# A change to a kernel

A Trainium2 kernel in Tile. Each change is traced through the code before it is run; then its result is given, and at the end why.

## The inputs

From the reference program:

~~~python
D_MODEL = 1024
BATCH = 1
SEQ = 2048
DEPTH = 1
CHUNK = 64
Q_BLOCK = 128
EPS = 1e-6
D_MIX = D_MODEL
M_HEADS = 4
M_WIDTH = D_MIX // 2
M_HEAD_DIM = M_WIDTH // M_HEADS
CONV_WIDTH = 4
A_HEADS = 4
A_WIDTH = D_MIX - M_WIDTH
A_HEAD_DIM = A_WIDTH // A_HEADS
A_QK_DIM = A_HEAD_DIM // 2
IN_SIZES = (2 * M_WIDTH, M_WIDTH, M_WIDTH, M_HEADS, M_HEADS, A_WIDTH, A_WIDTH, A_WIDTH)
IN_COLS = sum(IN_SIZES)
IN_SPLITS = tuple(int(s) for s in np.cumsum(IN_SIZES)[:-1])
N_GROUPS = 4
EXPERTS_PER_GROUP = 8
N_EXPERTS = N_GROUPS * EXPERTS_PER_GROUP
TOP_K = 2
D_EXPERT = D_MODEL // 2
MOE_BLOCK = 256
kernel_name = 'hymba_mlstm_diffattn_hmoe_block'
_drawn_inputs = setup_inputs
def setup_inputs(seed: int = 0) -> dict:
    key = jax.random.key(seed)
    ks = jax.random.split(key, 24)
    nrm = jax.random.normal
    f32 = jnp.float32
    L = DEPTH
    gain = lambda k, n: 1.0 + 0.01 * nrm(k, (L, n), f32)
    return {
        'x': nrm(ks[0], (BATCH, SEQ, D_MODEL), f32),
        'norm1_w': gain(ks[1], D_MODEL),
        'w_in': nrm(ks[2], (L, D_MODEL, IN_COLS), f32) * D_MODEL ** -0.5,
        'b_igate': 0.1 * nrm(ks[3], (L, M_HEADS), f32),
        'b_fgate': jnp.linspace(3.0, 6.0, M_HEADS, dtype=f32)[None, :] + 0.1 * nrm(ks[4], (L, M_HEADS), f32),
        'conv_w': nrm(ks[5], (L, CONV_WIDTH, 2 * M_WIDTH), f32) * CONV_WIDTH ** -0.5,
        'conv_b': 0.01 * nrm(ks[6], (L, 2 * M_WIDTH), f32),
        'm_norm_w': gain(ks[7], M_HEAD_DIM),
        'q_norm_w': gain(ks[8], A_QK_DIM),
        'k_norm_w': gain(ks[9], A_QK_DIM),
        'lambda_q1': 0.1 * nrm(ks[10], (L, A_QK_DIM), f32),
        'lambda_k1': 0.1 * nrm(ks[11], (L, A_QK_DIM), f32),
        'lambda_q2': 0.1 * nrm(ks[12], (L, A_QK_DIM), f32),
        'lambda_k2': 0.1 * nrm(ks[13], (L, A_QK_DIM), f32),
        'a_norm_w': gain(ks[14], A_HEAD_DIM),
        'w_out': nrm(ks[15], (L, D_MIX, D_MODEL), f32) * D_MIX ** -0.5,
        'norm2_w': gain(ks[16], D_MODEL),
        'w_group': nrm(ks[17], (L, D_MODEL, N_GROUPS), f32) * D_MODEL ** -0.5,
        'b_group': 0.01 * nrm(ks[18], (L, N_GROUPS), f32),
        'w_expert': nrm(ks[19], (L, D_MODEL, N_EXPERTS), f32) * D_MODEL ** -0.5,
        'b_expert': 0.01 * nrm(ks[20], (L, N_EXPERTS), f32),
        'w_gate': nrm(ks[21], (L, N_EXPERTS, D_MODEL, D_EXPERT), f32) * D_MODEL ** -0.5,
        'w_up': nrm(ks[22], (L, N_EXPERTS, D_MODEL, D_EXPERT), f32) * D_MODEL ** -0.5,
        'w_down': nrm(ks[23], (L, N_EXPERTS, D_EXPERT, D_MODEL), f32) * D_EXPERT ** -0.5,
    }
def setup_inputs(seed=0):
    import zlib
    import numpy as np
    out = dict(_drawn_inputs(seed))
    spreads = {}
    factors = {'b_igate': 64.0,
     'conv_b': 4.506,
     'm_norm_w': 3.869,
     'q_norm_w': 5.106,
     'k_norm_w': 4.231,
     'lambda_q1': 5.857,
     'a_norm_w': 4.498,
     'norm2_w': 3.208,
     'b_group': 5.835,
     'b_expert': 4.807}
    for name, (base, spread) in spreads.items():
        noise = np.random.default_rng([zlib.crc32(name.encode()), seed]).standard_normal(out[name].shape)
        drawn = base * np.exp(spread * noise) if base else spread * noise
        out[name] = __import__('jax').numpy.asarray(drawn.astype(out[name].dtype))
    for name, factor in factors.items():
        out[name] = (out[name] * factor).astype(out[name].dtype)
    return out
~~~

## The kernel

This version passes the check below. Parts that the changes do not touch are left out, as marked.

~~~python
import math
import concourse.bass as bass
import concourse.tile as tile
from concourse import mybir
from concourse.bass import ds
F32 = mybir.dt.float32
F32R = mybir.dt.float32r
BF16 = mybir.dt.bfloat16
I32 = mybir.dt.int32
U32 = mybir.dt.uint32
AF = mybir.ActivationFunctionType
OP = mybir.AluOpType
# ... lines 13 to 16 left out
P = 128
NB = S // P
DC = D // P
# ... lines 20 to 53 left out
M, Q = P // 2, P // 4
NEG = -1e30
def block_kernel(tc, a, out):
# ... lines 57 to 91 left out
    with tc.tile_pool(name="const", bufs=1) as cp, tc.tile_pool(name="dram", bufs=1, space=DRAM) as dp:
# ... lines 93 to 200 left out
        with tc.tile_pool(name="wa", bufs=1) as wap, tc.tile_pool(name="sa", bufs=2) as sx, \
                tc.tile_pool(name="pa", bufs=1, space=PSUM) as pp:
# ... lines 203 to 320 left out
        sp = rr.__enter__()
# ... lines 322 to 731 left out
        def load(slot, j, wg, wu, wd, queue=nc.sync):
# ... lines 733 to 766 left out
        with tc.tile_pool(name="oo", bufs=2, reuse_waits="tile") as sp, \
                tc.tile_pool(name="po", bufs=1, space=PSUM, reuse_waits="tile") as pp:
# ... lines 769 to 816 left out
            before = sp.tile([P, P], BF16, name="before", bufs=1)
# ... lines 818 to 933 left out
                at = sp.tile([P, NE], F32, name="at")
# ... lines 935 to 977 left out
                    if i + 1 < NB and d in (4, 6):
                        turn_block(i + 1, d // 2 - 2)
                if i < NB - 1:
                    finish_block(i, py)
            i = NB - 1
            finish_half(i, py, 0)
            for d in range(DC):
                part(d, 1)
                if d == 0:
                    route_b(i - 1)
                if d == 4:
                    turn_x2(i, 0)
                if d == 6:
                    logits(i, 0, 4)
            finish_half(i, py, 1)
            turn_x2(i, 1)
            logits(i, 4, DC)
            route_a(i)
            normed(i)
            route_b(i)
            t3 = sp.tile([NE, 3, NE], F32, name="t3", bufs=1)
            V.scalar_tensor_tensor(t3, cnt[:NE, None, :].to_broadcast([NE, 3, NE]), float(HEAVY), m3, op0=OP.is_gt, op1=OP.mult)
            oc = sp.tile([NE, 8], F32, name="oc", bufs=1)
            V.tensor_reduce(oc[:, 0:3], t3, axis=AX.X, op=OP.add)
            taken, total, mine, rest, ka, kb, key, rank = (oc[:, j:j + 1] for j in range(8))
            V.tensor_scalar(rest, total, -1.0, float(NE - FIXED), op0=OP.mult, op1=OP.add)
            V.tensor_scalar(kb, taken, pcol[:, 1:2], total, op0=OP.subtract, op1=OP.mult)
            V.tensor_scalar(ka, taken, LEAD, rest, op0=OP.add, op1=OP.mult)
            V.tensor_scalar(ka, ka, kb, mine, op0=OP.add, op1=OP.mult)
            V.tensor_scalar(key, ka, kb, pcol[:, 2:3], op0=OP.subtract, op1=OP.add)
            o1 = sp.tile([NE, NE], F32, name="o1", bufs=1)
            V.tensor_scalar(o1, ident[:NE, :NE], key, None, op0=OP.mult)
            kr = pp.tile([P, 2, NE], F32, name="prk")
            T.matmul(kr[:NE, 0, :], ones32, o1, start=True, stop=True)
            V.tensor_scalar(o1, kr[:NE, 0, :], key, None, op0=OP.is_lt)
            V.tensor_reduce(rank, o1, axis=AX.X, op=OP.add)
            V.tensor_scalar(o1, io32[:NE], rank, None, op0=OP.is_equal)
            V.tensor_tensor(t3[:, 0, :], cnt[:NE], m3[:, 2, :], OP.mult)
            V.tensor_reduce(ka, t3[:, 0, :], axis=AX.X, op=OP.add)
            kr = pp.tile([P, 2, NE], F32, name="prk")
            T.matmul(kr[:1, 0, :], pcol[:, 0:1], o1, start=True, stop=True)
            T.matmul(kr[:1, 1, :], ka, o1, start=True, stop=True)
            V.tensor_copy(cnti[:, :2 * NE].rearrange("o (k e) -> o k e", k=2), kr[:1])
            mc = sp.tile([1, 1], F32, name="mc")
            V.reduce_max(mc, cnt[0:1, :], axis=AX.X)
            V.tensor_copy(cnti[:, n_of:n_max], cnt[0:1, :])
            V.tensor_copy(cnti[:, n_max:], mc)
        keep.__exit__(None, None, None)
        sched = tc.manual_schedule()
        sched.__enter__()
        with tc.tile_pool(name="mo", bufs=2, reuse_waits="tile") as sp, \
                tc.tile_pool(name="pm", bufs=1, space=PSUM, reuse_waits="tile") as pp:
            R4 += [sp.tile([P, 2048], F32, name=f"R{j}", bufs=1) for j in range(EARLY, RAWS)]
            xg0 = sp.tile([P, D], F32, name="xg0", bufs=1)
            xg1 = sp.tile([P, D], F32, name="xg1", bufs=1)
            yE = sp.tile([P, D], F32, name="yE", bufs=1)
            for t in (xg0, xg1, yE):
                G.memset(t, 0.0)
            IX = {}
            def fetch_slots(i):
                if i < NE:
                    if i < FIXED:
                        eid[i] = i
                    else:
                        eid[i] = nc.values_load(cnti[:1, ids_at + i:ids_at + i + 1], engines=(mybir.EngineType.SP, mybir.EngineType.Activation)[:2 if i < 3 else 1], min_val=0,
                                                max_val=NE - 1, skip_runtime_bounds_check_because="a place's expert")
                    IX[i] = sp.tile([P, 2, 4], F32, name="ix2", bufs=AHEAD + 5)
                    e = eid[i]
                    nc.sync.dma_start(IX[i], tb_d[ds(e * SLOTS, 2 * P), :].rearrange("(k p) c -> p k c", p=P))
            def gather(ix, xg):
                G.indirect_dma_start(out=xg, out_offset=None, in_=h2_d,
                                     in_offset=bass.IndirectOffsetOnAxis(ap=ix[:, 0:1].bitcast(I32), axis=0),
                                     bounds_check=S - 1, oob_is_err=False)
            def new_xT():
                return sp.tile([P, 2, DC, P], F32R, name="xT")
            def turn(xT, xg, hfs=(0, 1)):
                for hf in hfs:
                    pt = pp.tile([P, 4, P], F32, name="pt", bufs=2)
                    for j in range(4):
                        T.transpose(pt[:, j, :], xg[:, (hf * 4 + j) * P:(hf * 4 + j + 1) * P], ident)
# ... lines 1058 to 1065 stand in the diff
                return th
            def new_pgu():
                return [pp.tile([P, 512], F32, name="pgu", bufs=2) for _ in range(2)]
            def new_py():
                return [pp.tile([P, 512], F32, name=f"py{n}", bufs=1) for n in range(2)]
            def new_hT():
                return sp.tile([P, 2, 4, P], F32R, name="hT", bufs=1)
            def ffn1(pgu, xT, d, w):
                wh, wl = (t.rearrange("p (m n) -> p m n", m=2) for t in w)
                for c in range(2):
                    n = slice(c * 256, (c + 1) * 256)
                    for m, (l, r) in enumerate(((0, wh), (0, wl), (1, wh))):
                        T.matmul(pgu[c], xT[:, l, d, :], r[:, :, n], start=d == 0 and m == 0, stop=d == DC - 1 and m == 2)
            def turn_h(th, hT, c):
                pt = pp.tile([P, 4, P], F32, name="pt", bufs=2)
                for j in range(2):
                    T.transpose(pt[:, j, :], th[:, j * P:(j + 1) * P], ident)
                b = slice(c * 2, c * 2 + 2)
                split_h(hT[:, 0, b, :], pt[:, 0:2, :])
                split_l(hT[:, 1, b, :], pt[:, 0:2, :], hT[:, 0, b, :])
            def ffn2(py, hT, f, w):
                wh, wl = w
                for n in range(2):
                    c = slice(n * 512, (n + 1) * 512)
                    for m, (l, r) in enumerate(((0, wh), (0, wl), (1, wh))):
                        T.matmul(py[n], hT[:, l, f, :], r[:, c], start=f == 0 and m == 0, stop=f == 3 and m == 2)
            def emit(py, ix):
                y = sp.tile([P, D], F32, name="y")
                for n in range(2):
                    A.activation(y[:, n * 512:(n + 1) * 512], py[n], AF.Copy, scale=ix[:, 1:2])
                scatter(y, ix)
            def scatter(y, ix):
                G.indirect_dma_start(out=out, out_offset=bass.IndirectOffsetOnAxis(ap=ix[:, 2:3].bitcast(I32), axis=0),
                                     in_=y, in_offset=None, compute_op=OP.add)
            def few_turn_x(m, r0):
                xH = sp.tile([P, DC, M], F32, name="xH", bufs=1)
                for hf in range(2):
                    pt = pp.tile([P, 4, P], F32, name="pt", bufs=2)
                    for j in range(4):
                        T.transpose(pt[:, j, :m], xg1[r0:r0 + m, (hf * 4 + j) * P:(hf * 4 + j + 1) * P],
# ... lines 1106 to 1112 stand in the diff
                    for q in range(P // m):
# ... lines 1114 to 1120 stand in the diff
                A.activation(hH[:, c, :], pt[:, 0, :], AF.Copy)
            def few_ffn2(hH, e, m):
                px = pp.tile([P, 512], F32, name="px", bufs=2)
                n, w = P // m, D * m // P
                for f in range(4):
                    raw = R4[(6 * e + 4 + f // 2) % RAWS][:, f % 2 * 1024:(f % 2 + 1) * 1024]
                    for q in range(n):
# ... lines 1128 to 1140 stand in the diff
                    A.activation(yE[r0:r0 + m, q * w:(q + 1) * w], px[q * m:(q + 1) * m, :w], AF.Copy)
                G.tensor_scalar(yE[r0:r0 + m], yE[r0:r0 + m], IX[e][r0:r0 + m, 1, 1:2], None, op0=OP.mult)
            def few_return(e, m):
                scatter(yE[:m], IX[e][:m, 1])
            engines = [mybir.EngineType.PE, mybir.EngineType.DVE, mybir.EngineType.Activation, mybir.EngineType.Pool]
            why = "counts of 2048 tokens"
            for i in range(AHEAD):
                fetch_slots(i)
            gather(IX[0][:, 0], xg1)
            gather(IX[1][:, 0], xg0)
            for u in range(LOOK):
                ready(u)
            xT = new_xT()
            turn(xT, xg1)
            for t in range(EARLY, RAWS):
                load_next(t, nc.scalar)
            py, hT, th, waiting = None, None, None, None
            for e in range(NE + 1):
                u = first_half(e)
                fetch_slots(e + AHEAD)
                if e < NE:
                    n = nc.values_load(cnti[:1, n_at + e:n_at + e + 1], min_val=0, max_val=S, skip_runtime_bounds_check_because=why)
                    gather(IX[e][:, 1], xg1)
                    xTn = new_xT() if e + 1 < NE else None
                    pgu = new_pgu()
                    for d in range(DC):
                        ffn1(pgu, xT, d, parts((u + d) // 2, d % 2))
                        ready(u + d + LOOK)
                        if d < 2 and e:
                            if d == 0:
                                hT = new_hT()
                            turn_h(th[d], hT, d)
                        if d == 2 and waiting:
                            emit(*waiting)
                        if d in (3, 5) and xTn is not None:
                            turn(xTn, xg0, (d // 4,))
                            if d == 5 and e + 2 < NE:
# ... lines 1178 to 1184 stand in the diff
                    emit(*waiting)
                    hT = new_hT()
                    for d in range(2):
                        turn_h(th[d], hT, d)
                    thn = None
                if e:
                    py = new_py()
                def down(f):
                    if e:
# ... lines 1194 to 1237 stand in the diff
                    xT, th = xTn, thn
            emit(*waiting)
            sched.__exit__(None, None, None)
            n = nc.values_load(cnti[:1, n_max:], min_val=0, max_val=S, skip_runtime_bounds_check_because=why)
            with tc.If(n > 2 * P):
                with tc.For_i(0, NE, 1) as e:
                    ne = nc.values_load(cnti[:1, ds(n_of + e, 1)], min_val=0, max_val=S, skip_runtime_bounds_check_because=why)
                    with tc.If(ne > 2 * P):
                        with tc.For_i(2 * P, ne, P) as s0:
                            ix = sp.tile([P, 4], F32, name="ix")
                            nc.sync.dma_start(ix, tb_d[ds(e * SLOTS + s0, P), :])
                            gather(ix, xg0)
                            w = [a[k][0, ds(e, 1)].rearrange("o k n -> (o k) n") for k in ("w_gate", "w_up", "w_down")]
                            for j in range(6):
                                load(j, j, *w)
                            hT, py, pgu = new_hT(), new_py(), new_pgu()
                            xT = new_xT()
                            turn(xT, xg0)
                            for d in range(DC):
                                split(d // 2, d // 2, d % 2)
                                ffn1(pgu, xT, d, parts(d // 2, d % 2))
                            for c in range(2):
                                turn_h(hidden(pgu[c], 256), hT, c)
                            for f in range(4):
                                split(4 + f // 2, f // 2, f % 2)
                                ffn2(py, hT, f, parts(f // 2, f % 2))
                            emit(py, ix)
        ring_b.__exit__(None, None, None)
        ring_c.__exit__(None, None, None)
        ring_a.__exit__(None, None, None)
_INS = ["x", "norm1_w", "w_in", "b_igate", "b_fgate", "conv_w", "conv_b", "m_norm_w", "q_norm_w", "k_norm_w",
        "lambda_q1", "lambda_k1", "lambda_q2", "lambda_k2", "a_norm_w", "w_out", "norm2_w", "w_group", "b_group",
        "w_expert", "b_expert", "w_gate", "w_up", "w_down"]
def kernel(**inputs):
    import numpy as np
    import concourse.bacc as bacc
    from concourse.bass_utils import run_bass_kernel_spmd
    nc = bacc.Bacc("TRN2", target_bir_lowering=False, num_devices=1)
    arrays, aps = {}, {}
    for name in _INS:
        arr = np.ascontiguousarray(inputs[name])
        arrays[name] = arr
        aps[name] = nc.dram_tensor(name, arr.shape, mybir.dt.from_np(arr.dtype), kind="ExternalInput").ap()
    out = nc.dram_tensor("out", (OROWS, D), F32, kind="ExternalOutput").ap()
    with tile.TileContext(nc) as tc:
        block_kernel(tc, aps, out)
    r = run_bass_kernel_spmd(nc, [arrays], core_ids=[0])
    return r.results[0]["out"][:S].reshape(1, S, D)
~~~

## The check

Each version is built for the chip and then run in the instruction-level simulator with its race detector on. The run must end, and the outputs must be finite and agree with the reference within bounds. A version can fail by a data race, a semaphore race, a deadlock, NaN or inf, wrong values, a read of memory that it has not written, or a refusal by the build. The simulator fills memory that was never written with NaN and refuses most reads of bytes that still belong to an earlier tile. Tile gives a tile its slot at its first write; tiles of one tag take their slots in the order in which the code first writes them, while other ready work may be reordered; a deadlock over slots is found when the kernel is built.

## Change 1, to the kernel above

~~~diff
--- before.py
+++ after.py
@@ -1058,8 +1058,8 @@
                     h = slice(hf * 4, hf * 4 + 4)
                     split_h(xT[:, 0, h, :], pt)
                     split_l(xT[:, 1, h, :], pt, xT[:, 0, h, :])
-            def hidden(pgu, n, tag=None):
-                th = sp.tile([P, n], F32, name=f"th{n}", tag=tag or f"th{n}", bufs=1 if tag else 2)
+            def hidden(pgu, n):
+                th = sp.tile([P, n], F32, name=f"th{n}", tag=f"th{n}")
                 A.activation(th, pgu[:, :n], AF.Tanh, scale=0.5)
                 V.scalar_tensor_tensor(th, th, 1.0, pgu[:, :n], op0=OP.add, op1=OP.mult)
                 V.tensor_tensor(th, pgu[:, n:2 * n], th, OP.mult)
@@ -1106,7 +1106,7 @@
                                     ident[r0:r0 + m, r0:r0 + m])
                     A.activation(xH[:, hf * 4:hf * 4 + 4, :m], pt[:, :, :m], AF.Copy)
                 return xH
-            def few_ffn1(xH, e, m, c, tag=None):
+            def few_ffn1(xH, e, m, c):
                 px = pp.tile([P, 512], F32, name="px", bufs=2)
                 for d in range(DC):
                     w = R4[(6 * e + d // 2) % RAWS][:, d % 2 * 1024:(d % 2 + 1) * 1024].rearrange("p (m n) -> p m n", m=2)
@@ -1114,7 +1114,7 @@
                         h = c * 2 + q
                         T.matmul(px[q * m:(q + 1) * m, :2 * P], xH[:, d, :m], w[:, :, h * P:(h + 1) * P],
                                  start=d == 0, stop=d == DC - 1, skip_group_check=True)
-                return hidden(px, P, tag)
+                return hidden(px, P)
             def few_turn_h(th, hH, c):
                 pt = pp.tile([P, 4, P], F32, name="pt", bufs=2)
                 T.transpose(pt[:, 0, :], th, ident)
@@ -1128,13 +1128,13 @@
                         T.matmul(px[q * m:(q + 1) * m, :w], hH[:, f // n, f % n * m:(f % n + 1) * m],
                                  raw[:, q * w:(q + 1) * w], start=f == 0, stop=f == 3, skip_group_check=True)
                 return px
-            def few_up(e, m, xH, tag=None):
-                return [few_ffn1(xH, e, m, c, tag) for c in range(m // Q)]
-            def few_down(e, m, th):
+            def few_up(e, m, xH):
+                return [few_ffn1(xH, e, m, c) for c in range(m // Q)]
+            def few_turn(th):
                 hH = sp.tile([P, 2, P], F32, name="hH", bufs=1)
                 for c, t in enumerate(th):
                     few_turn_h(t, hH, c)
-                return few_ffn2(hH, e, m)
+                return hH
             def few_emit(e, m, r0, px):
                 w = D * m // P
                 for q in range(P // m):
@@ -1178,7 +1178,7 @@
                                 gather(IX[e + 2][:, 0], xg0)
                         if d in (3, 5) and e:
                             done(e - 1, 4 + d // 4)
-                        if d == 4:
+                        if d == 3:
                             tc.mark_branch_hint_location(f"more{e}", n > P, engines)
                     thn = [hidden(p, 256) for p in pgu]
                 else:
@@ -1194,44 +1194,53 @@
                         v = first_half(e) + (8 if e < NE else 0) + f
                         ffn2(py, hT, f, parts(v // 2, v % 2))
                         ready(v + LOOK)
-                down(0)
-                down(1)
                 if e < NE:
                     with tc.If(n > P, label=f"more{e}", preferred_fallthrough_block=True) as more:
-                        tc.mark_branch_hint_location(f"more{e}b", n > P + Q, engines)
+                        tc.mark_branch_hint_location(f"more{e}b", n <= P + Q, engines)
                         xH = few_turn_x(Q, 0)
-                        down(2)
-                        ta = few_up(e, Q, xH, "thA")
-                        with tc.If(n > P + Q, label=f"more{e}b", preferred_fallthrough_block=True) as many:
-                            tc.mark_branch_hint_location(f"more{e}c", n > P + M, engines)
+                        down(0)
+                        ta = few_up(e, Q, xH)
+                        with tc.If(n <= P + Q, label=f"more{e}b", preferred_fallthrough_block=False) as single:
+                            down(1)
+                            hH = few_turn(ta)
+                            down(2)
+                            few_emit(e, Q, 0, few_ffn2(hH, e, Q))
+                            down(3)
+                            few_return(e, Q)
+                        with single.Else():
+                            tc.mark_branch_hint_location(f"more{e}c", n <= P + M, engines)
                             xH = few_turn_x(Q, Q)
-                            pa = few_down(e, Q, ta)
+                            down(1)
+                            hH = few_turn(ta)
                             tb = few_up(e, Q, xH)
-                            few_emit(e, Q, 0, pa)
-                            down(3)
-                            pb = few_down(e, Q, tb)
-                            with tc.If(n > P + M, label=f"more{e}c", preferred_fallthrough_block=True) as most:
+                            pa = few_ffn2(hH, e, Q)
+                            down(2)
+                            with tc.If(n <= P + M, label=f"more{e}c", preferred_fallthrough_block=False) as double:
+                                few_emit(e, Q, 0, pa)
+                                hH = few_turn(tb)
+                                down(3)
+                                few_emit(e, Q, Q, few_ffn2(hH, e, Q))
+                                few_return(e, M)
+                            with double.Else():
                                 xH = few_turn_x(M, M)
+                                few_emit(e, Q, 0, pa)
+                                hH = few_turn(tb)
+                                pb = few_ffn2(hH, e, Q)
                                 few_emit(e, Q, Q, pb)
-                                few_emit(e, M, M, few_down(e, M, few_up(e, M, xH)))
+                                td=few_up(e, M, xH)
+                                down(3)
+                                few_emit(e, M, M, few_ffn2(few_turn(td), e, M))
                                 few_return(e, P)
-                            with most.Else():
-                                few_emit(e, Q, Q, pb)
-                                few_return(e, M)
-                        with many.Else():
-                            down(3)
-                            few_emit(e, Q, 0, few_down(e, Q, ta))
-                            few_return(e, Q)
                         for j in range(4):
                             done(e, j)
                     with more.Else():
-                        down(2)
-                        down(3)
+                        for f in range(4):
+                            down(f)
                         for j in range(4):
                             done(e, j)
                 else:
-                    down(2)
-                    down(3)
+                    for f in range(4):
+                        down(f)
                 if e:
                     waiting = (py, IX[e - 1][:, 0])
                 if e < NE:
~~~

### Trace

1. The diff, hunk by hunk.
 - `hidden` loses its `tag` argument. Every 128-wide result now uses SBUF tag `th128` with the pool's `bufs=2`; tag `thA` disappears.
 - `few_ffn1` and `few_up` lose the argument too. PSUM tag `px` (2 slots) is unchanged.
 - `few_down` is divided into `few_turn` (SBUF tag `hH`, 1 slot, PSUM tag `pt`) and a separate `few_ffn2`.
 - The hint for `more{e}` moves from `d == 4` to `d == 3`.
 - `down(0)` and `down(1)` move from before the branch into the branches. The two inner conditions are inverted, with the light path first and the heavy path in `Else`. `down`, `few_turn`, `few_ffn2` and `few_emit` are reordered. Buffers: `py0`, `py1`, `hT`, `xH`, `hH`, `px`, `th128`, `yE`, `xg1`.

2. Does each path still do the right work? With P=128, Q=32, M=64:
 - n=130 takes `more`, then `single`: rows 0..31, with `few_return(e, Q)` scattering 32 rows.
 - n=170 fails `n <= 160` and takes `double`: rows 0..31 and 32..63, with `few_return(e, M)`.
 - n=250 fails `n <= 192`: rows 0..31, 32..63, then 64..127, with `few_return(e, P)`.
 - n=160 gave the old `many.Else` and now gives `single`; n=192 gave `most.Else` and now gives `double`. The boundaries agree.

3. Is every `down(f)` issued exactly once per path, in order?
 - `single`: 0, 1, 2, 3.
 - `double`: 0 and 1, then 2 before the inner test, then 3.
 - The innermost `Else`: 0, 1, 2, 3, with 3 after `td`.
 - `more.Else` and e=NE: a loop over four.

 In `ffn2`, start comes only at f=0, m=0 and stop at f=3, m=2, so each path has one complete group per `py` bank. The `px` and `pt` matmuls between them write other live tiles, hence other banks, and cannot clear the `has_written` bits of `py`; the Trainium skill's PSUM page limits that clear to one bank and the written quadrants. At e=0 `down` does nothing.

4. Do `th128`'s two slots suffice without `thA`? On the heaviest path the tiles are `ta`, `tb`, `td[0]`, `td[1]`. `ta` is read by `few_turn(ta)` in `single` and in `single.Else`; both stand before `tb` is written. `tb` is read by `few_turn(tb)` in `double` and in `double.Else`; both stand before `td`. Even if a release needs the accessors of both branches, none stands after the next claimant in the code. The old order put the four-tile path first, with another reader of `ta` later in `many.Else`; the inversion removes that. No cycle.

5. `px`, two slots. The sequence on the heaviest path:
 - `ta`'s px is read by `hidden`.
 - `tb`'s px is read by `hidden`.
 - `pa` is held until `few_emit(e, Q, 0, pa)`, which both inner branches issue before any further `px`. In `double` the following `few_ffn2` therefore needs one slot, and `tb`'s is free.
 - In `double.Else`, `pb` is taken after `pa` is emitted and is itself emitted before `td`'s two; the final one follows the `hidden` reads.

 At most two are live, so this closes.

6. `hH` and `xH`, one slot each. In `single.Else`, `few_turn(ta)` fills `hH` and `few_ffn2(hH, e, Q)` reads it before either branch calls `few_turn(tb)`. In the last branch `few_ffn2` for `tb` precedes `few_turn(td)`. Each `xH` is consumed by `few_up` before the next `few_turn_x`: Q at 0, Q at 32, then M at 64. For `td`, M//Q = 2 tiles feed c=0 and c=1, the two halves of `hH`. For Q tiles only c=0 is written, and `few_ffn2` reads `f // 4 = 0` with columns up to 128. No unwritten half is read.

7. `yE` and the return. Every `few_return` follows the emits of all its rows. In `single` only `down(3)` lies between, and it does not touch `yE`. `done(e, j)` for the raw weights still follows all `few_ffn1` reads, and raw blocks 4 and 5 are still released by `done(e - 1, ...)` in the next trip.

8. The moved `down(0)` makes the first write of `py` fall inside a branch. Is a slot available? The old `py` is read by `emit(*waiting)` at d=2 of the same trip, before the branch, so there is no slot deadlock. At e=1 `waiting` is None and the slots are fresh.

9. Is the reuse ordered in both branches? In `more` the first matmul must wait for ScalarE's read of the old `py`. In `more.Else` the first matmul needs the same wait, and the textually first writer is in the other branch. The old code took the slot before the branch, so this access is new. ScalarE is FIFO per the Trainium skill, so any later ScalarE result that TensorE awaits would cover it; whether such a wait exists depends on `LOOK` and the split engines, which are left out. Tile derives the dependencies and generates the waits, and nothing printed shows them dropped in an `Else`. This stays a residual risk without a printed failing line.

10. `ready(v + LOOK)` is now issued for f=0 and 1 in each branch. The earlier text already issued it for f=2 in two branches and for f=3 in three, so a Python-side effect that occurs once only would already have shown. Its body is left out. The weights of `down` are expert e-1's, and each path issues the calls in the order 0..3, so the ring's order is unchanged per path.

11. Hints and builder. `n` is loaded at the top of the trip, so the `d == 3` mark reads a set register. Each mark's condition now matches its `If`: `n <= P + Q` with `more{e}b`, `n <= P + M` with `more{e}c`, each mark on the path to its `If`. `preferred_fallthrough_block=False` and the `<=` form are new, and no printed line rejects them. SBUF shrinks by 512 bytes per partition; PSUM tags are unchanged. No operand moves to another engine.

12. Weighing. Slot cycles, stale reads and wrong branches close in steps 2 to 7. The riskiest new access is the first `py` write inside `more` and `more.Else`; the `emit(*waiting)` at d=2 frees its slot beforehand, and Tile's generated waits must order it. A race there is possible but not shown. The forecast is that the check passes.

Verdict before the run: it passes the check (chance of passing: 73 in 100).

### Result

The version deadlocked.

~~~text
DeadlockException: Deadlock detected!
Tile th128_18600 (needed by I-18504, BassTileConditionalBlock from kernel.py::1218) is waiting for a slot of tag 'th128' (without tag= or offset=, a tile's tag is its name) of pool 'mo' (bufs=2); all of that tag's slots are held by th128_18387, th128_18483.
If the tiles on a line above must be live at the same time, raise bufs= for their tag or give some of them another tag.
  line 1291, in kernel: with tile.TileContext(nc) as tc:
~~~

## Trying a fix

Line 1218, counted from the last hunk's header, is `with tc.If(n <= P + M, ...) as double`. That block waits for `th128_18600`, by position `td[0]`; the holders `th128_18387` and `th128_18483` fit `ta` and `tb`. Tile schedules an `If` with its `Else` as one unit. `ta`, written outside `single`, is read in both its branches, so it stays held until that unit ends; `tb` likewise until `double` ends. `td` is claimed inside both. Dropping `thA` and moving `few_turn(tb)` into the inner branches set this off; step 4 counted only textual last reads. As written, `td` needs two slots beside two held ones: four. The repair tried here supplies three and keeps one `td` tile live at a time. Turning `tb` early instead would hold the only `hH` across `double`.

~~~diff
--- before.py
+++ after.py
@@ -1060,5 +1060,5 @@
                     split_l(xT[:, 1, h, :], pt, xT[:, 0, h, :])
             def hidden(pgu, n):
-                th = sp.tile([P, n], F32, name=f"th{n}", tag=f"th{n}")
+                th = sp.tile([P, n], F32, name=f"th{n}", tag=f"th{n}", bufs=3 if n == P else 2)
                 A.activation(th, pgu[:, :n], AF.Tanh, scale=0.5)
                 V.scalar_tensor_tensor(th, th, 1.0, pgu[:, :n], op0=OP.add, op1=OP.mult)
@@ -1228,7 +1228,10 @@
                                 pb = few_ffn2(hH, e, Q)
                                 few_emit(e, Q, Q, pb)
-                                td=few_up(e, M, xH)
+                                hH = sp.tile([P, 2, P], F32, name="hH", bufs=1)
+                                few_turn_h(few_ffn1(xH, e, M, 0), hH, 0)
+                                td = few_ffn1(xH, e, M, 1)
                                 down(3)
-                                few_emit(e, M, M, few_ffn2(few_turn(td), e, M))
+                                few_turn_h(td, hH, 1)
+                                few_emit(e, M, M, few_ffn2(hH, e, M))
                                 few_return(e, P)
                         for j in range(4):
~~~

With `ta` and `tb` held, the third slot serves the two `td` tiles in turn, since the first is transposed before the second is written. Three slots of 512 bytes equal the old `thA` plus two `th128`, so space is as in the passing kernel. `pa` holds one `px` across `double`; the other uses follow each other in the second slot. `hH` is reused only after `pb`. The first `py` writes inside branches remain the main risk, yet passing is likelier. Chance of passing: 71 in 100.

The patched version deadlocked.

~~~text
DeadlockException: Deadlock detected!
Tile th128_18601 (needed by I-18504, BassTileConditionalBlock from kernel.py::1218) is waiting for a slot of tag 'th128' (without tag= or offset=, a tile's tag is its name) of pool 'mo' (bufs=3); only 2 of that tag's slots are held (by th128_18387, th128_18483), but this control-flow block can't start until as many are free as its body uses.
If the tiles on a line above must be live at the same time, raise bufs= for their tag or give some of them another tag.
  line 1294, in kernel: with tile.TileContext(nc) as tc:
~~~

### A second try, on top of the first

The run shows that the patch fell short: the cause stands, with the same block and the same two holders, `th128_18387` and `th128_18483`, by position `ta` and `tb`. The new message adds the rule the first try missed. The `double` block cannot start until as many slots of `th128` are free as its body uses. Its body writes two `th128` tiles, and one of three slots is free, so placing their uses one after the other within the shared tag did not bring the count to one. Either `th128` gets four slots, 512 bytes more than the passing kernel, or the two `td` tiles get a one-slot tag of their own. The latter keeps the space equal: `th128` holds `ta` and `tb`, and `thD` carries `td` in turn.

~~~diff
--- before.py
+++ after.py
@@ -1059,6 +1059,6 @@
                     split_h(xT[:, 0, h, :], pt)
                     split_l(xT[:, 1, h, :], pt, xT[:, 0, h, :])
-            def hidden(pgu, n):
-                th = sp.tile([P, n], F32, name=f"th{n}", tag=f"th{n}", bufs=3 if n == P else 2)
+            def hidden(pgu, n, tag=None):
+                th = sp.tile([P, n], F32, name=f"th{n}", tag=tag or f"th{n}", bufs=1 if tag else 2)
                 A.activation(th, pgu[:, :n], AF.Tanh, scale=0.5)
                 V.scalar_tensor_tensor(th, th, 1.0, pgu[:, :n], op0=OP.add, op1=OP.mult)
@@ -1107,5 +1107,5 @@
                     A.activation(xH[:, hf * 4:hf * 4 + 4, :m], pt[:, :, :m], AF.Copy)
                 return xH
-            def few_ffn1(xH, e, m, c):
+            def few_ffn1(xH, e, m, c, tag=None):
                 px = pp.tile([P, 512], F32, name="px", bufs=2)
                 for d in range(DC):
@@ -1115,5 +1115,5 @@
                         T.matmul(px[q * m:(q + 1) * m, :2 * P], xH[:, d, :m], w[:, :, h * P:(h + 1) * P],
                                  start=d == 0, stop=d == DC - 1, skip_group_check=True)
-                return hidden(px, P)
+                return hidden(px, P, tag)
             def few_turn_h(th, hH, c):
                 pt = pp.tile([P, 4, P], F32, name="pt", bufs=2)
@@ -1229,6 +1229,6 @@
                                 few_emit(e, Q, Q, pb)
                                 hH = sp.tile([P, 2, P], F32, name="hH", bufs=1)
-                                few_turn_h(few_ffn1(xH, e, M, 0), hH, 0)
-                                td = few_ffn1(xH, e, M, 1)
+                                few_turn_h(few_ffn1(xH, e, M, 0, "thD"), hH, 0)
+                                td = few_ffn1(xH, e, M, 1, "thD")
                                 down(3)
                                 few_turn_h(td, hH, 1)
~~~

The `double` block now writes no `th128` tile, and `thD` is free on entry, with the first `td` tile transposed before the second is written. The one-slot `hH`, also written more than once in that body, was not named in the message. Space equals that of the passing kernel. The remaining risks are `px`, with `pa` held across the block as `pb` was in the old order, and the first `py` writes inside branches. Passing is the likelier outcome. Chance of passing: 74 in 100.

The patched version passed the check.

The run confirms that a separate one-slot tag closes the deadlock; nothing was run on a chip. The patch cures the fault, but gives up part of the tag merge and the 512 bytes that it saved, and the second `td` tile is now written only after the first has been transposed. "Either `th128` gets four slots" names too few ways: with three slots, `tb` could be turned early, as the passing kernel turned it before its innermost `If`. That "would hold the only `hH`" only while its `few_ffn2` stays inside. With that moved out too, `pa` or `pb` must be emitted before `double`, or `pa` and `pb` would hold both `px` slots.

## Why change 1 failed

Tile schedules an `If` as one discrete unit, a rule of the language, so a tile written outside and read inside keeps its slot until the block ends. By the second message, the `double` block starts only with as many free `th128` slots as its body uses. Before the change, `"thA"` kept `ta` out of `th128`, and `few_down(e, Q, tb)` read `tb` before the innermost `If`, leaving two slots for the last `few_up`.

On a chip. The build stops while the instructions are being ordered, so no program exists and nothing reaches a chip.

The trace in hindsight. Step 4 went wrong: "Even if a release needs the accessors of both branches, none stands after the next claimant in the code ... No cycle." It assumed a slot returns after its last reader in text order, even when reader and claimant sit inside one `If` unit. The inversion puts both reads of `ta` ahead of `td` in the text, but both stand inside the block, so it frees no slot. Step 12 repeated the error when it took the slot cycles as closed.

The removed lines showed the need: `bufs=1 if tag else 2`, and `pb = few_down(e, Q, tb)` ahead of the innermost `If`. Step 1 noted that `thA` disappears and step 4 listed the four tiles, but no step counted them as live at once across the blocks.

Step 5 frees `pa`'s slot at `few_emit`, inside the block; by the same rule it stays held, though the other `px` tiles can follow one another through the second slot, and the patched version passed with that order. The messages do not show why one free slot was enough for `px` and not for `th128`. The residual doubt of step 9 is not a fault the check found: the patched version also has `down(0)` inside `more` and `more.Else`.

To carry over. When a change merges pool tags or moves a tile's reader into a Tile `If`, count each tile that is written before the block and read in it as live until the whole block ends, and add the slots of that tag that the block's body uses before comparing with `bufs`; writing the body's tiles in turn may not lower that number, while a tag of their own with one slot bounds it.
